# A change to a kernel

A Trainium2 kernel in raw Bass. Each change is traced through the code before it is run; then its result is given, and at the end why.

## The inputs

From the reference program:

~~~python
D_MODEL = 2048
BATCH = 1
SEQ = 256
DEPTH = 1
DEC_BATCH = 8
DEC_SEQ = 4
PAST_LEN = 2048
PAGE_SIZE = 128
MIX_WIDTH = D_MODEL
GLA_WIDTH = MIX_WIDTH // 2
GLA_HEADS = 4
GLA_DV = GLA_WIDTH // GLA_HEADS
GLA_DK = GLA_DV // 2
GLA_GATE_RANK = 16
GLA_TAU = 16.0
GLA_CHUNK = 16
MOBA_WIDTH = MIX_WIDTH - GLA_WIDTH
MOBA_HEADS = 8
MOBA_DH = MOBA_WIDTH // MOBA_HEADS
MOBA_BLOCK = 256
MOBA_TOPK = 3
MOBA_QBLOCK = 16
PEER_HEADS = 8
PEER_NKEYS = 128
PEER_EXPERTS = PEER_NKEYS * PEER_NKEYS
PEER_TOPK = 16
PEER_QDIM = 128
PEER_TOKEN_BLOCK = 128
PLE_DIM = 256
RMS_EPS = 1e-6
IN_WIDTHS = (GLA_HEADS * GLA_DK, GLA_HEADS * GLA_DK, GLA_WIDTH, GLA_WIDTH, GLA_GATE_RANK,
             MOBA_WIDTH, MOBA_WIDTH, MOBA_WIDTH)
IN_TOTAL = sum(IN_WIDTHS)
kernel_name = 'hymba_gla_moba_peer_decode_step'
_drawn_inputs = setup_inputs
def setup_inputs(seed: int = 0) -> dict:
    key = jax.random.key(seed)
    ks = jax.random.split(key, 24)
    n_pages = PAST_LEN // PAGE_SIZE
    n_used = DEC_BATCH * n_pages
    n_phys = n_used + (n_used + 3) // 4
    D = D_MODEL
    gla_k = GLA_HEADS * GLA_DK
    def nrm(k, shape, s=1.0):
        return s * jax.random.normal(k, shape, jnp.float32)
    return {
        'x_prompt': nrm(ks[0], (BATCH, SEQ, D)),
        'x_sample': nrm(ks[1], (DEC_BATCH, DEC_SEQ, D)),
        'cache_k': nrm(ks[2], (DEPTH, n_phys, PAGE_SIZE, MOBA_HEADS, MOBA_DH)),
        'cache_v': nrm(ks[3], (DEPTH, n_phys, PAGE_SIZE, MOBA_HEADS, MOBA_DH)),
        'state_gla': nrm(ks[4], (DEPTH, DEC_BATCH, GLA_HEADS, GLA_DK, GLA_DV)),
        'page_table': jax.random.permutation(ks[5], n_phys)[:n_used].reshape(DEC_BATCH, n_pages).astype(jnp.int32),
        'p_prompt': nrm(ks[6], (DEPTH, BATCH, SEQ, PLE_DIM)),
        'p_sample': nrm(ks[7], (DEPTH, DEC_BATCH, DEC_SEQ, PLE_DIM)),
        'g_mix': 1.0 + nrm(ks[8], (DEPTH, D), 0.1),
        'w_in': nrm(ks[9], (DEPTH, D, IN_TOTAL), D ** -0.5),
        'w_gate_up': nrm(ks[10], (DEPTH, GLA_GATE_RANK, gla_k), GLA_GATE_RANK ** -0.5),
        'b_gate': nrm(ks[11], (DEPTH, gla_k), 0.1),
        'g_gla_out': 1.0 + nrm(ks[12], (DEPTH, GLA_DV), 0.1),
        'w_out': nrm(ks[13], (DEPTH, MIX_WIDTH, D), MIX_WIDTH ** -0.5),
        'g_ffn': 1.0 + nrm(ks[14], (DEPTH, D), 0.1),
        'w_peer_q': nrm(ks[15], (DEPTH, D, PEER_HEADS * PEER_QDIM), D ** -0.5),
        'peer_sub_keys': nrm(ks[16], (DEPTH, PEER_HEADS, 2, PEER_NKEYS, PEER_QDIM // 2), (PEER_QDIM // 2) ** -0.5),
        'peer_u': nrm(ks[17], (DEPTH, PEER_EXPERTS, D), D ** -0.5),
        'peer_v': nrm(ks[18], (DEPTH, PEER_EXPERTS, D), PEER_HEADS ** -0.5),
        'w_ple_gate': nrm(ks[19], (DEPTH, D, D), D ** -0.5),
        'w_ple_proj': nrm(ks[20], (DEPTH, PLE_DIM, D), PLE_DIM ** -0.5),
        'g_final': 1.0 + nrm(ks[21], (D,), 0.1),
    }
def setup_inputs(seed=0):
    import zlib
    import numpy as np
    out = dict(_drawn_inputs(seed))
    spreads = {}
    factors = {}
    for name, (base, spread) in spreads.items():
        noise = np.random.default_rng([zlib.crc32(name.encode()), seed]).standard_normal(out[name].shape)
        drawn = base * np.exp(spread * noise) if base else spread * noise
        out[name] = __import__('jax').numpy.asarray(drawn.astype(out[name].dtype))
    for name, factor in factors.items():
        out[name] = (out[name] * factor).astype(out[name].dtype)
    return out
~~~

## The kernel

This version passes the check below. Parts that the changes do not touch are left out, as marked.

~~~python
from contextlib import ExitStack
import numpy as np
import concourse.bass as bass
from concourse import mybir
F32 = mybir.dt.float32
I32 = mybir.dt.int32
U32 = mybir.dt.uint32
ALU = mybir.AluOpType
ACT = mybir.ActivationFunctionType
AX = mybir.AxisListType
P = 128
D = 2048
KT = D // P
T = 256
DB, TQ = 8, 4
TS = DB * TQ
N = T + TS
# ... lines 18 to 20 left out
GH, GDK, GDV = 4, 128, 256
MH, DH = 8, 128
RANK = 16
PH, PK, PKEYS = 8, 16, 128
# ... lines 25 to 29 left out
LOW = -3e38
SCALE = float(DH) ** -0.5
QG, KG, RG, VG, QM, KM, VM = 0, 4, 8, 16, 24, 32, 40
# ... lines 33 to 39 stand in the diff
WS = WT + KT * RANK
UNITS = 8
# ... lines 42 to 49 left out
LEVELS = (1, 2, 3, 4, 5, 6, 7)
NCONST = 11
ZW = 32
class Link:
    def __init__(self, eng, sem):
        self.eng, self.sem, self.n, self.turn, self.per = eng, sem, 0, None, 0
# ... lines 56 to 62 left out
        self.turn, self.per, self.first = turn, per, self.n
# ... lines 64 to 66 left out
        self.turn = None
def program(nc, A, O):
    ctx = ExitStack()
    with ctx:
        def sb(name, shape, dt=F32):
            return ctx.enter_context(nc.sbuf_tensor(name, shape, dt))
        def sem(name):
            return ctx.enter_context(nc.semaphore(name))
        xT = sb("xT", [P, KT, N])
        aT = sb("aT", [P, KT, N])
        wring = sb("wring", [P, SLOTS, WS])
        big = sb("big", [P, 28160])
        ident = sb("ident", [P, P])
# ... lines 80 to 92 left out
        qe = sb("qe", [P, GH, TS])
        tokb = sb("tokb", [TS, DB])
        fold = sb("fold", [P, TS])
        proj = big[:, 0:NIN * N].rearrange("p (j n) -> p j n", n=N)
        vnat = big[:, NIN * N:NIN * N + 3 * D].rearrange("p (t c) -> p t c", c=D)
        kept = ([vnat[:, t, i * 512:(i + 1) * 512] for t in range(3) for i in range(2)] +
                [subk[:, :, :].rearrange("p h k -> p (h k)")[:, i * 512:(i + 1) * 512] for i in range(2)])
        flatx = xT[:, :, :].rearrange("p k n -> p (k n)")
# ... lines 101 to 115 stand in the diff
        vmflat = big[:, VM * N:VM * N + 2 * 1024]
        vpage = ([kflat[:, r * 1024:(r + 1) * 1024] for r in range(8)] + [vmflat[:, r * 1024:(r + 1) * 1024] for r in range(2)] +
                 [states[:, r, :] for r in (1, 2)])
        gstate = [kflat[:, i * 1024:(i + 1) * 1024] for i in range(2)]
        vb = [kflat[0:TS, (2 + i) * 1024:(3 + i) * 1024] for i in range(2)]
        kend = kflat[:, 4096:4096 + 3 * 512].rearrange("p (t c) -> p t c", c=512)
        kendT = kflat[:, 5632:5632 + GH * N].rearrange("p (h n) -> p h n", n=N)
# ... lines 123 to 216 left out
        wgu = st[:, 512:1024]
        ps = ctx.enter_context(nc.psum_tensor("ps", [P, 8, 512], F32))
        epsc = small[:, 20:21]
        def sems(text):
            return [sem(n) for n in text.split()]
        subk_in = sem("subk_in")
# ... lines 223 to 229 stand in the diff
        ones_set, eps_set, gmix_in, raw_set = sems("ones_set eps_set gmix_in raw_set")
        squares, sum_sq, roots, normed, y_ready = sems("squares sum_sq roots normed y_ready")
        sq_added, emb_mm, emb_out = sems("sq_added emb_mm emb_out")
        z_done, z_out, gate_mm, gate_out, loga_ln = sems("z_done z_out gate_mm gate_out loga_ln")
        vt_done, vt_out = sems("vt_done vt_out")
        exps_in, exps_out = sems("exps_in exps_out")
        lev_in, lev_mm, lev_out = sems("lev_in lev_mm lev_out")
        kend_in, kexp_out, kend_t, kend_out = sems("kend_in kexp_out kend_t kend_out")
        og_mm, og_out, gs_mm, gs_out = sems("og_mm og_out gs_mm gs_out")
        state_in = [sem(f"state_in{i}") for i in range(2)]
        state_out, states_gone, vb_done, state_mm, state_new = sems("state_out states_gone vb_done state_mm state_new")
        og_sq, og_ssum, og_rt, silu_done, og_done = sems("og_sq og_ssum og_rt silu_done og_done")
        pb_done, pq_mm, pq_s, pe_done, pp_done, pt_mm, pt_out, po_mm, po_out = sems(
            "pb_done pq_mm pq_s pe_done pp_done pt_mm pt_out po_mm po_out")
        k_in = [sem(f"k_in{i}") for i in range(4)]
        v_in = [sem(f"v_in{i}") for i in range(3)]
        k_free, v_free = sems("k_free v_free")
        kept_in, own_mm = sems("kept_in own_mm")
        qp_done, sc_out, sx_done, rden_done, pT_mm, pT_out, pv_done, so_out, sot_mm, sot_out, onat_out, onat_mm = sems(
            "qp_done sc_out sx_done rden_done pT_mm pT_out pv_done so_out sot_mm sot_out onat_out onat_mm")
        bsum_mm, sel_in, sel_mm, max_in, max_mm, top_in, top_mm, den_mm = sems(
            "bsum_mm sel_in sel_mm max_in max_mm top_in top_mm den_mm")
        query_mm, query_out, score_mm, score_out, cn_mm, cn_out = sems("query_mm query_out score_mm score_out cn_mm cn_out")
        u_in = [sem(f"u_in{k}") for k in range(UR)]
        vt_in = [sem(f"vt_in{k}") for k in range(VR)]
        top_done, exp_done, late_idx, u_read, gelu_done, coef_done = sems("top_done exp_done late_idx u_read gelu_done coef_done")
        diag_set, pe_units, yn_out, yt_mm, yt_out = sems("diag_set pe_units yn_out yt_mm yt_out")
        sig_done, gate_done, el_done, sqr_done, ssq_mm, tile_mm = sems("sig_done gate_done el_done sqr_done ssq_mm tile_mm")
        pass_in = [sem(f"pass_in{k}") for k in range(3)]
# ... lines 259 to 266 stand in the diff
        HS_OUT, HST_MM, HST_OUT, GATES_MM, GATES_OUT, HS_NEW, HS_SQ, SS_MM, SS_OUT, YS_READY = range(1, 11)
# ... lines 268 to 275 stand in the diff
        turns = NU // UNITS
        heads = 2 * PH
# ... lines 278 to 286 left out
        def _(sp):
# ... lines 288 to 292 left out
            sp.dma_start(gmix[:, :], A["g_mix"]).then_inc(gmix_in, 16)
            for k in range(SLOTS):
                sp.dma_start(wring[:, k, 0:WT], A["w_in"][k + NIN - NMO, :, :]).then_inc(w_in[k], 16)
            for dst, src in consts:
                sp.dma_start(dst, src).then_inc(const_in, 16)
            def weights(turn, width, src, first):
                for k in range(SLOTS):
                    sp.wait_ge(w_slots_free, (turn + first) * SLOTS + k + 1)
                    sp.dma_start(wring[:, k, 0:width], src[bass.ds(turn * SLOTS + k, 1), :, :]
                                 .rearrange("a p w -> p (a w)")).then_inc(w_in[k], 16)
            def k_pages(group, ring):
                for pg in range(4):
                    page = sp.value_load(pages[0:1, bass.ds(group * 4 + pg, 1)], min_val=0, max_val=n_pages - 1)
                    sp.dma_start(kpage[ring * 4 + pg],
                                 A["kT"][bass.ds(page, 1), :, :].rearrange("a p c -> p (a c)")).then_inc(k_in[ring], 16)
            def v_pages(group):
# ... lines 309 to 313 left out
                    sp.wait_ge(v_free, group - 2)
                for pg in range(4):
# ... lines 316 to 325 stand in the diff
                             .rearrange("a p w -> p (a w)")).then_inc(w_in[k], 16)
            moba_weights(1, 0)
# ... lines 328 to 340 left out
            for dst, src in ((sbias, "sbias"), (sown, "sown"), (rows, "rows"), (torows, "torows"), (alike, "alike"), (spread, "spread")):
                sp.dma_start(dst, A[src]).then_inc(attn_in, 16)
            with sp.Fori(2, NMO // SLOTS - 1) as i:
                for k in range(SLOTS):
                    for c in range(2):
                        if c:
                            moba_weights(i + 1, k)
                        sp.wait_ge(k_free, i * 8 + (2 * k + c - 15))
# ... lines 349 to 387 stand in the diff
            with sp.Fori(1, NOUT // SLOTS) as i:
                weights(i, WT, A["w_out"], W_OUT)
            for h in range(NPQ):
                if h < 2:
                    sp.wait_ge(w_slots_free, NMO + NOUT + h + 1)
                else:
                    sp.wait_ge(query_mm, h - 1)
                sp.dma_start(wring[:, h % 2, 0:WT], A["w_pq"][h, :, :]).then_inc(w_in[h % 2], 16)
# ... lines 396 to 398 left out
            sp.dma_start(pleT, A["pleT"]).then_inc(ple_in, 16)
            sp.wait_ge(top_done, tops.index(heads + PH - 1) + 1)
            for k in range(2):
                sp.dma_start(pnat[k], A["w_pp"][:, k, :]).then_inc(ple_in, 16)
            sp.dma_start(gfins, A["g_fins"]).then_inc(ple_in, 16)
            sp.dma_start(alike2, A["alike"]).then_inc(ple_in, 16)
# ... lines 405 to 481 left out
        def _(act):
# ... lines 483 to 493 left out
            def value_out(m):
# ... lines 495 to 497 left out
                act.activation(vnat[0:n, t, (2 * (m < 6) + q) * 512:(2 * (m < 6) + q + 1) * 512], ps[0:n, vbank[m], :], ACT.Copy).then_inc(vt_out, 1)
# ... lines 499 to 505 left out
            act.activation(zT, ps[:, 6, 0:N], ACT.Copy).then_inc(z_out, 1)
# ... lines 507 to 511 left out
            act.wait_ge(gate_out, GH)
            own(act.activation(ek, eq, ACT.Abs))
            own(act.activation(ek, ek, ACT.Exp, scale=-1.0))
            act.activation(ek, ek, ACT.Ln, bias=1.0).then_inc(loga_ln, 1)
            act.wait_ge(banks_free, 2 * SLOTS)
            with act.Fori(1, NMO // SLOTS) as i:
# ... lines 518 to 527 stand in the diff
                act.activation(sownp, sownp, ACT.Exp, bias=small[0:TS, 16:17], accum_out=small[0:TS, 19:20]).then_inc(sx_done, 1)
            def probabilities_out(b):
                act.wait_ge(pT_mm, b + 1)
# ... lines 531 to 544 stand in the diff
            act.activation(ebend[:, :, :], cumb[:, :, T + TQ - 1:N:TQ], ACT.Exp).then_inc(kexp_out, 1)
            def decays(m):
                n = N if m < 2 else T
                act.wait_ge(exps_in, m + 1)
                act.activation(eq[:, :, 0:n], dist_e[:, :, 0:n], ACT.Relu, scale=-1.0)
                own(act.activation(ek[:, :, 0:n], dist_e[:, :, 0:n], ACT.Relu))
                act.activation(eq[:, :, 0:n], eq[:, :, 0:n], ACT.Exp, scale=-1.0)
                act.activation(ek[:, :, 0:n], ek[:, :, 0:n], ACT.Exp, scale=-1.0).then_inc(exps_out, 1)
            def prompt_exps(h):
                s = h % 2
                if h >= 2:
                    act.wait_ge(pq_s, h - 1)
                act.activation(pbias[s], pdist, ACT.Copy, scale=2.0 ** (-8.0 * (h + 1) / MH)).then_inc(pb_done, 1)
                act.wait_ge(pq_s, h + 1)
                for q, (lo, n) in enumerate(((0, P), (P, 2 * P))):
                    act.activation(pprob[s][:, lo:lo + n], pprob[s][:, lo:lo + n], ACT.Exp, bias=small[:, 4 * s + q:4 * s + q + 1],
                                   accum_out=small[:, 8 + 4 * s + q:9 + 4 * s + q]).then_inc(pe_done, 1)
            def prompt_copies(h):
                act.wait_ge(pt_mm, h + 1)
# ... lines 564 to 570 stand in the diff
                    for t, (lo, n) in enumerate(TT):
                        act.wait_ge(kend_t, t + 1)
                        act.activation(kend[0:n, t, :], ps[0:n, 4 + t, :], ACT.Copy).then_inc(kend_out, 1)
# ... lines 574 to 580 stand in the diff
            for h in range(GH):
                act.wait_ge(og_ssum, h + 1)
                act.activation(ek[:, h, :], ps[:, 6 + h % 2, 0:N], ACT.Sqrt, bias=epsc, scale=1.0 / GDV).then_inc(og_rt, 1)
            root(2)
            act.wait_ge(gs_mm, 1)
            own(act.activation(gsp[:, 0:512], ps[:, 4, :], ACT.Copy))
            act.activation(gsp[:, 512:1024], ps[:, 5, :], ACT.Copy).then_inc(gs_out, 1)
            def query_copied(h):
                act.wait_ge(query_mm, h + 1)
                act.activation(qpT[:, h, :], ps[:, h % 2, 0:N], ACT.Copy).then_inc(query_out, 1)
            def scores_copied(h):
                act.wait_ge(score_mm, h + 1)
                for hf in range(2):
                    act.activation(scores01[:, h, :, hf, :], ps[:, 2 + 2 * (h % 2) + hf, 0:2 * P].rearrange("p (t k) -> p t k", k=P),
                                   ACT.Copy).then_inc(score_out, 1)
            def turned(t):
                for q in range(4):
                    act.wait_ge(cn_mm, 4 * t + q + 1)
                    act.activation(cnat[:, t, q * 512:(q + 1) * 512], ps[:, 4 + q, :], ACT.Copy).then_inc(cn_out, 1)
# ... lines 600 to 687 left out
            act.activation(hs, ps[:, 0, :], ACT.Copy).then_inc(sample_step, 1)
            act.wait_ge(sample_step, HST_MM)
            act.activation(hsT, ps[:, 1, :], ACT.Copy).then_inc(sample_step, 1)
# ... lines 691 to 694 left out
            act.wait_ge(sample_step, SS_MM)
            act.activation(ssum, ps[:, 1, 0:1], ACT.Sqrt, bias=epsc, scale=1.0 / D).then_inc(sample_step, 1)
# ... lines 697 to 703 stand in the diff
                pe.matmul(ps[:, 7, 0:N], ones[:, :], rstd[:, :], start=True, stop=True).then_inc(sum_sq, 1)
            def tiles(i, first, rhs, normed_first=None):
                for k in range(SLOTS):
                    pe.wait_ge(w_in[k], (i + first + 1) * 16)
# ... lines 708 to 713 left out
                    mm.then_inc(w_slots_free, 1)
            for k in range(SLOTS):
# ... lines 716 to 718 left out
                pe.wait_ge(w_in[k], 16)
# ... lines 720 to 726 left out
            for kt in range(KT):
                c = kt % 4
                mm = pe.matmul(ps[c * ZW:(c + 1) * ZW, 6, 0:N], wz[:, kt, :], aT[:, kt, :], start=(kt < 4), stop=(kt >= KT - 4),
                               tile_position=(0, c * ZW), skip_group_check=True)
# ... lines 731 to 760 left out
            def turn_value(m):
                t, q = (m % 6) // 2, m % 2
                lo, n = TT[t]
                if m >= 4:
                    pe.wait_ge(vt_out, m - 3)
                for f in range(4):
                    mm = pe.transpose(ps[0:n, vbank[m], f * P:(f + 1) * P], proj[:, (VM if m < 6 else VG) + 4 * q + f, lo:lo + n], ident[:, :])
                mm.then_inc(vt_done, 1)
# ... lines 769 to 772 left out
            def own_scores(b):
                pe.wait_ge(qp_done, DB + b + 1)
                if b:
                    pe.wait_ge(pT_out, 2 * b)
                for h in range(MH):
                    mm = pe.matmul(ps[0:TS, 5, 2 * TS:3 * TS], qpad[:, h * TS:(h + 1) * TS], proj[:, KM + h, T:N], start=(h == 0), stop=(h == MH - 1))
                mm.then_inc(own_mm, 1)
            def block_sums(b):
                pe.wait_ge(kept_in, b + 3)
                if b:
                    pe.wait_ge(rden_done, b)
                for a in range(2):
                    mm = pe.matmul(ps[0:TS, 2, a:NBLK:2], rowpair[a], psums[:, b * NG:(b + 1) * NG], start=True, stop=True)
                mm.then_inc(bsum_mm, 1)
            def masks_back(b):
                pe.wait_ge(sel_in, b + 1)
                for a in range(2):
                    mm = pe.matmul(ps[:, 2, 0:NG], torows[:, a * P:(a + 1) * P], s8[:, 40 + a:48:2], start=(a == 0), stop=(a == 1))
                mm.then_inc(sel_mm, 1)
            def row_maxima(b):
                pe.wait_ge(max_in, b + 1)
                for j in range(4):
                    mm = pe.matmul(ps[0:TS, 2, j:j + 1], rowof[j], psum8[:, 4:5], start=True, stop=True)
                mm.then_inc(max_mm, 1)
            def maximum_back(b):
                pe.wait_ge(top_in, b + 1)
                pe.matmul(ps[:, 2, 0:1], torows[:, 2 * P:3 * P], s8[:, 48:49], start=True, stop=True).then_inc(top_mm, 1)
            def turn(b):
                pe.wait_ge(sx_done, 2 * b + 2)
                then_plain(pe)
                for g in range(NG):
                    pe.transpose(ps[:, 4, g * P:(g + 1) * P], kept[b][:, g * PAGE:(g + 1) * PAGE], ident[:, :])
# ... lines 805 to 817 stand in the diff
            def values(b, g):
                if g == 0:
                    pe.wait_ge(pT_out, 2 * b + 2)
                    if b:
                        pe.wait_ge(so_out, 2 * b)
                pe.wait_ge(v_in[(4 * b + g) % 3], ((4 * b + g) // 3 + 1) * 64)
                for c in range(2):
                    for j in range(4):
                        mm = pe.matmul(ps[j * TS:(j + 1) * TS, 6 + c, :], sprobT[:, g * P + j * TS:g * P + (j + 1) * TS],
                                       vpage[4 * ((4 * b + g) % 3) + j][:, c * 512:(c + 1) * 512], start=(g == 0), stop=(g == NG - 1 and j != 2 + c),
                                       tile_position=(0, j * TS))
                mm.then_inc(v_free, 1)
                if g == NG - 1:
                    for c in range(2):
                        j = 2 + c
                        mm = pe.matmul(ps[j * TS:(j + 1) * TS, 6 + c, :], sownT, vnat[0:TS, 2, 1024 + c * 512:1024 + (c + 1) * 512],
                                       start=False, stop=True, tile_position=(0, j * TS))
                    mm.then_inc(pv_done, 1)
            def own_heads(b):
                pe.wait_ge(so_out, 2 * b + 2)
                for c in range(2):
# ... lines 839 to 881 stand in the diff
                               start=True, stop=True)
            mm.then_inc(onat_mm, 1)
            pe.wait_ge(sot_out, 1)
            def level(m):
                pe.wait_ge(lev_in, m + 1)
                q_, k_ = (qs, ks) if m else (proj[:, QG:QG + 4, :], proj[:, KG:KG + 4, :])
# ... lines 888 to 895 left out
                if m <= 2:
                    for h in range(GH):
                        mm = pe.matmul(ps[0:TS, 2, h * TS:(h + 1) * TS], k_[:, h, T:N], q_[:, h, T:N], start=True, stop=True)
                mm.then_inc(lev_mm, 1)
            def request_state(b):
                pe.wait_ge(state_in[b % 2], (b // 2 + 1) * 16)
# ... lines 902 to 910 stand in the diff
                mm.then_inc(state_mm, 1)
            def prompt_scores(h):
                if h:
                    pe.wait_ge(pq_s, h)
                pe.matmul(ps[:, 6, 0:P], proj[:, QM + h, 0:P], proj[:, KM + h, 0:P], start=True, stop=True)
                pe.matmul(ps[:, 6, P:3 * P], proj[:, QM + h, P:T], proj[:, KM + h, 0:T], start=True, stop=True).then_inc(pq_mm, 1)
            def prompt_values(h):
# ... lines 918 to 923 left out
                mm.then_inc(pt_mm, 1)
# ... lines 925 to 932 left out
            for t, (lo, n) in enumerate(TT):
                for h in range(GH):
                    mm = pe.transpose(ps[0:n, 4 + t, h * P:(h + 1) * P], kendT[:, h, lo:lo + n], ident[:, :])
# ... lines 936 to 947 stand in the diff
                h, c = j // 2, j % 2
                if j >= 2:
                    pe.wait_ge(og_out, j - 1)
                bank = 4 + j % 2
                v0, v1, v2 = (vnat[0:n, t, h * GDV + c * P:h * GDV + (c + 1) * P] for t, (_, n) in enumerate(TT))
                pe.matmul(ps[:, bank, T:N], v2, gatt_s[:, h * TS:(h + 1) * TS], start=True, stop=True)
                pe.matmul(ps[:, bank, 0:P], v0, gatt[:, h * P:(h + 1) * P], start=True, stop=True)
                pe.matmul(ps[:, bank, P:T], v0, gatt_top[:, h * P:(h + 1) * P], start=True, stop=False)
                pe.matmul(ps[:, bank, P:T], v1, gatt[:, 512 + h * P:512 + (h + 1) * P], start=False, stop=True).then_inc(og_mm, 1)
            pe.wait_ge(po_out, MH)
# ... lines 958 to 1046 left out
            def embedding(m):
# ... lines 1048 to 1052 left out
                bank = 1 + m % 3
# ... lines 1054 to 1137 left out
        def _(dve):
# ... lines 1139 to 1169 left out
            for lo in (0, P):
                for h in range(GH):
                    ins = dve.tensor_tensor_scan(cumb[:, h, lo:lo + P], ones[:, :], dist_e[:, h, lo:lo + P],
# ... lines 1173 to 1186 left out
            def keep_scores(b):
                dve.wait_ge(k_free, (b + 1) * NG)
                bank = ps[:, 4 + b % 2, :]
# ... lines 1190 to 1246 left out
            dve.tensor_copy(proj[:, OT + 8:OT + 16, T:N], ps[:, 2, 0:MH * TS].rearrange("p (h t) -> p h t", t=TS)).then_inc(sot_out, 1)
            for h in range(GH):
                dve.tensor_scalar(kendT[:, h, 0:T], cumb[:, h, 0:T], -1.0, cumb[:, h, T - 1:T], ALU.mult, ALU.add)
# ... lines 1250 to 1256 stand in the diff
                B = 2 << m
                n = N if m < 2 else T
                blocks = lambda a: a.rearrange("p (c x) -> p c x", x=B)
                for h in range(GH):
                    src = blocks(cumb[:, h, 0:n])
                    ins = dve.tensor_tensor(blocks(dist_e[:, h, 0:n]), src, src[:, :, B // 2 - 1:B // 2].broadcast_to([P, n // B, B]), ALU.subtract)
                ins.then_inc(exps_in, 1)
            def decayed(m):
# ... lines 1265 to 1267 left out
                dve.tensor_tensor(ks[:, :, 0:n], proj[:, KG:KG + 4, 0:n], ek[:, :, 0:n], ALU.mult).then_inc(lev_in, 1)
                dve.wait_ge(lev_in, m + 2)
            def add_level(m):
                dve.wait_ge(lev_mm, m + 1)
                if m == len(LEVELS) + 1:
                    dve.tensor_copy(gatt_top, ps[:, 0, :]).then_inc(lev_out, 1)
# ... lines 1274 to 1279 left out
                for c, n, w, to, tmp in parts:
                    mk = mask[0:n, 0:w].rearrange("p (o t) -> p o t", o=1).broadcast_to([n, GH, w])
                    ins = dve.tensor_tensor(v(tmp if m else to, w), v(ps[0:n, c, 0:GH * w], w), mk, ALU.mult)
                own(ins)
                if m:
                    for c, n, w, to, tmp in parts:
                        ins = dve.tensor_tensor(to, to, tmp, ALU.add)
# ... lines 1287 to 1296 stand in the diff
                                                   in1=ps[:, 4 + h // 2, (h % 2) * GDV:(h % 2 + 1) * GDV], op0=ALU.mult, op1=ALU.add)
                ins.then_inc(state_new, 1)
            def prompt_scores(h):
# ... lines 1300 to 1302 left out
                if h >= 2:
                    dve.wait_ge(pt_mm, h - 1)
                own(dve.scalar_tensor_tensor(out=pprob[s], in0=ps[:, 6, 0:384], scalar=SCALE, in1=pbias[s], op0=ALU.mult, op1=ALU.add))
                dve.tensor_reduce(small[:, 4 * s:4 * s + 1], pprob[s][:, 0:P], AX.X, ALU.max, negate=True)
                dve.tensor_reduce(small[:, 4 * s + 1:4 * s + 2], pprob[s][:, P:3 * P], AX.X, ALU.max, negate=True).then_inc(pq_s, 1)
            def prompt_probabilities(h):
                s = h % 2
                dve.wait_ge(pe_done, 2 * h + 2)
                own(dve.reciprocal(small[:, 8 + 4 * s:10 + 4 * s], small[:, 8 + 4 * s:10 + 4 * s]))
                dve.tensor_scalar(pprob[s][:, 0:P], pprob[s][:, 0:P], small[:, 8 + 4 * s:9 + 4 * s], None, ALU.mult)
# ... lines 1313 to 1319 stand in the diff
                own_values(m)
                if m:
# ... lines 1322 to 1325 left out
                add_level(m)
                decayed(m)
# ... lines 1328 to 1335 stand in the diff
                if j == 0:
                    dve.wait_ge(state_new, DB)
                dve.tensor_copy(o_[:, 0:T], b_[:, 0:T])
                dve.tensor_tensor(o_[:, T:N], o_[:, T:N], b_[:, T:N], ALU.add).then_inc(og_out, 1)
            dve.wait_ge(silu_done, 1)
            for h in range(GH):
                dve.wait_ge(og_rt, h + 1)
                own(dve.reciprocal(ek[:, h, :], ek[:, h, :]))
                for j in (2 * h, 2 * h + 1):
                    ins = dve.scalar_tensor_tensor(out=proj[:, OT + j, :], in0=proj[:, OT + j, :], scalar=ggla[:, j % 2:j % 2 + 1],
                                                   in1=ek[:, h, :], op0=ALU.mult, op1=ALU.mult)
                own(ins)
                for j in (2 * h, 2 * h + 1):
                    dve.tensor_tensor(proj[:, OT + j, :], proj[:, OT + j, :], proj[:, RG + j, :], ALU.mult).then_inc(og_done, 1)
            for j in range(16):
                ins = dve.memset(iota16[:, j:j + 1], float(j))
# ... lines 1352 to 1365 left out
            def top16(lists, values, index):
                for r in range(2):
                    at = slice(8 * r, 8 * r + 8)
                    for l, x in enumerate(lists):
                        ins = dve.max(values[l][:, at], x)
                    own(ins)
                    then_plain(dve)
                    for l, x in enumerate(lists):
                        ins = dve.max_index(index[l][:, at], values[l][:, at], x)
                    own(ins)
                    then_plain(dve)
                    if r == 0:
                        for l, x in enumerate(lists):
                            ins = dve.match_replace(x, values[l][:, at], x, LOW)
# ... lines 1380 to 1387 left out
            def top_pairs(head):
# ... lines 1389 to 1399 left out
                for s in range(2):
                    ins = dve.tensor_tensor(onehot[:, s], iota16.rearrange("p (o i) -> p o i", o=1).broadcast_to([P, 16, 16]),
                                            posf[:, s].rearrange("p (k o) -> p k o", o=1).broadcast_to([P, 16, 16]), ALU.is_equal)
                own(ins)
                for s in range(2):
                    ins = dve.tensor_tensor(onehot[:, s], onehot[:, s], halff[:, s].rearrange("p (o i) -> p o i", o=1).broadcast_to([P, 16, 16]), ALU.mult)
# ... lines 1406 to 1425 left out
            def quarters(x):
                for g in range(1, 4):
                    part = slice(TS * g, TS * g + TS)
                    ins = dve.tensor_copy(x[part, 2 * P:2 * P + TS], x[part, 2 * P + TS * g:2 * P + TS * g + TS])
                return ins
            def add_back(t):
                lo, n = TT[t]
                dve.wait_ge(yt_mm, t + 1)
                for q in range(4):
                    x_ = xT[:, 4 * q:4 * q + 4, lo:lo + n]
                    ins = dve.tensor_tensor(x_, x_, ps[:, 4 * (t % 2) + q, :].rearrange("p (k n) -> p k n", n=P)[:, :, 0:n], ALU.add)
# ... lines 1437 to 1441 left out
            for i in range(heads):
                j0 = i * PK
                more, rest = i + 1 < heads, 1 <= i <= PH
# ... lines 1445 to 1525 left out
def _weight_tiles(w):
    r, c = w.shape
    return w.reshape(r // P, P, c // P, P).transpose(2, 1, 0, 3).reshape(c // P, P, -1)
def _features(x):
    return x.T.reshape(-1, P, x.shape[0]).transpose(1, 0, 2)
def _constants():
# ... lines 1532 to 1542 left out
    tok = np.arange(TS)
    own = [np.where((tok // TQ == b) & (tok % TQ <= row_q), row_slope * (tok % TQ - row_q), NEG) for b in range(DB)]
    f = lambda a: np.ascontiguousarray(a, dtype=np.float32)
    return {
        "ident": f(np.eye(P)),
        "masks": f(np.stack(masks, 1)),
        "pdist": f(np.concatenate([dist[0][:, 0:P], dist[1]], 1)),
        "sbias": f(past),
        "sown": f(np.stack(own, 1)),
        "rows": f(np.concatenate(pair + page, 1)),
        "torows": f(np.concatenate([pair[0].T, pair[1].T, of_query.T], 1)),
# ... lines 1554 to 1559 stand in the diff
    import concourse.bacc as bacc
    from concourse.bass_utils import run_bass_kernel_spmd
    x = {k: np.asarray(v) for k, v in inputs.items()}
    w_in = x["w_in"][0]
    c = np.cumsum([0, 512, 512, 1024, 1024, RANK, 1024, 1024, 1024])
    col = lambda i: w_in[:, c[i]:c[i + 1]]
    gain = lambda g: g.reshape(-1, P).T
    tokens = np.concatenate([x["x_prompt"].reshape(T, D), x["x_sample"].reshape(TS, D)])
    ple = np.concatenate([x["p_prompt"].reshape(T, PLE), x["p_sample"].reshape(TS, PLE)])
# ... lines 1569 to 1575 stand in the diff
        "g_mix": gain(x["g_mix"][0]),
        "g_ffn": gain(x["g_ffn"][0]),
        "g_fin": gain(x["g_final"]),
        "g_gla": gain(x["g_gla_out"][0]),
        "w_out": _weight_tiles(x["w_out"][0]),
        "w_pq": _weight_tiles(x["w_peer_q"][0]),
# ... lines 1582 to 1597 left out
    A = {k[3:]: nc.dram_tensor(k, v.shape, mybir.dt.from_np(v.dtype), kind="ExternalInput").ap() for k, v in arrays.items()}
# ... lines 1599 to 1609 left out
~~~

## The check

Each version is built for the chip and then run in the instruction-level simulator with its race detector on. The run must end, and the outputs must be finite and agree with the reference within bounds. A version can fail by a data race, a semaphore race, a deadlock, NaN or inf, wrong values, a read of memory that it has not written, or a refusal by the build. The simulator fills memory that was never written with NaN and refuses most reads of bytes that still belong to an earlier tile.

## Change 1, to the kernel above

~~~diff
--- before.py
+++ after.py
@@ -33,7 +33,8 @@
 OT = VG
 NIN = 48
 NMO = 24
-GT3 = (NIN - NMO) // DB
+NGL = NIN - NMO
+LATE_TILES = 6
 NOUT, NPQ, NPLE = 16, 8, 16
 SLOTS = 4
 WT = KT * P
@@ -101,15 +102,20 @@
         flata = aT[:, :, :].rearrange("p k n -> p (k n)")
         chunk = [r[:, i * GH * N:(i + 1) * GH * N].rearrange("p (h n) -> p h n", n=N)
                  for r in (flatx, flata) for i in range(4)]
-        cumb, dist_e, eq, ek, qs, ks = chunk[0:6]
+        cumb, dist_e, eq, ek = chunk[0:4]
+        late23 = wring[:, 2:SLOTS, :].rearrange("p s w -> p (s w)")
+        qs, ks = (late23[:, i * GH * N:(i + 1) * GH * N].rearrange("p (h n) -> p h n", n=N) for i in range(2))
         osq = flatx[:, 0:8 * N].rearrange("p (j n) -> p j n", n=N)
         st = states[:, :, :].rearrange("p s c -> p (s c)")
         gatt, gatt_s, gatt_top = st[:, 0:1024], st[0:TS, 1024:1152], st[:, 1152:1664]
         gtmp, gtmp_s = st[:, 1664:2688], st[0:TS, 2688:2816]
         gsp = st[:, 1024:2048]
-        pdist = flata[:, 2304:2688]
-        pbias = [flata[:, 2688 + i * 384:3072 + i * 384] for i in range(2)]
-        pprob = [flata[:, 3456 + i * 384:3840 + i * 384] for i in range(2)]
+        pdist = late23[:, 2304:2688]
+        pbias = [late23[:, 2688 + i * 384:3072 + i * 384] for i in range(2)]
+        pprob = [late23[:, 3456 + i * 384:3840 + i * 384] for i in range(2)]
+        ofrequest = late23[:, 4224:4224 + DB * TS]
+        qeb = [st[:, 2816 + i * P:2816 + (i + 1) * P] for i in range(2)]
+        snat = st[:, 2816:3072]
         kflat = big[:, NIN * N + 3 * D:NIN * N + 3 * D + 8 * 1024]
         kpage = ([big[:, r * 1024:(r + 1) * 1024] for r in range(6)] + [states[:, r, :] for r in (1, 2)] +
                  [kflat[:, r * 1024:(r + 1) * 1024] for r in range(8)])
@@ -223,7 +229,8 @@
         const_in, x_again, late_in, ple_in = sems("const_in x_again late_in ple_in")
         x_in = [sem(f"x_in{q}") for q in range(4)]
         sums_done, attn_in, gproj_free, gbank_free = sems("sums_done attn_in gproj_free gbank_free")
-        gproj_in = [sem(f"gproj_in{j}") for j in range(GT3)]
+        gproj_in = [sem(f"gproj_in{j}") for j in range(2)]
+        snat_out, snat_mm = sems("snat_out snat_mm")
         w_in = [sem(f"w_in{k}") for k in range(SLOTS)]
         w_slots_free = sem("w_slots_free")
         banks_free = sem("banks_free")
@@ -259,8 +266,8 @@
         wple_in = ([(pass_in[p % 3], 16 * (p // 3 + 1)) for p in range(8)] +
                    [(w_in[k], (NMO + NOUT) // SLOTS * 16 + (64 if k < 2 else 0) + 16) for k in range(SLOTS)] +
                    [(x_in[k], 32) for k in range(4)])
-        again_in = [sem(f"again_in{k}") for k in range(2)] + gproj_in
-        again_at = [16, 16] + [DB * 16 + 16] * GT3
+        again_in = [sem(f"again_in{k}") for k in range(3)] + gproj_in
+        again_at = [16] * 3 + [NGL // 2 * 16 + 16] * 2
         sq_summed = sem("sq_summed")
         sample_step = sem("sample_step")
         dve_own, act_own, stored, kv_stored, waits_over = sems("dve_own act_own stored kv_stored waits_over")
@@ -268,8 +275,9 @@
         block = ctx.enter_context(nc.Block())
         TT = [(0, P), (P, P), (T, TS)]
         NG = NPG // 4
-        vbank = (0, 1, 2, 3, 0, 1, 0, 3, 4, 5, 0, 3)
-        gbank = (3, 0)
+        vbank = (0, 1, 2, 3, 0, 1, 4, 5, 3, 0, 4, 5)
+        gbank = [(3, 0)[n % 2] for n in range(NGL - LATE_TILES)] + [2] * LATE_TILES
+        place = [n if n < 8 else VG + n - 8 if n < 16 else RG + n - 16 for n in range(NGL)]
         W_OUT, W_PQ = NMO // SLOTS, (NMO + NOUT) // SLOTS
         n_pages = A["kT"].shape[0]
         tile_of = lambda j: min(j // P, 2)
@@ -316,10 +324,12 @@
                     page = sp.value_load(pages[0:1, group * 4 + pg:group * 4 + pg + 1], min_val=0, max_val=n_pages - 1)
                     sp.dma_start(vpage[(group % 3) * 4 + pg],
                                  A["v"][bass.ds(page, 1), :, :].rearrange("a p c -> p (a c)")).then_inc(v_in[group % 3], 16)
-            def gla_weights(b, j):
-                sp.wait_ge(gproj_free, b * GT3 + j + 1)
-                sp.dma_start(wring[:, j, 0:WT], A["w_in"][bass.ds(b * GT3 + j, 1), :, :]
-                             .rearrange("a p w -> p (a w)")).then_inc(gproj_in[j], 16)
+            def gla_weights(n):
+                if n < 2:
+                    sp.wait_ge(w_slots_free, NMO + n + 1)
+                else:
+                    sp.wait_ge(gproj_free, n - 1)
+                sp.dma_start(wring[:, n % 2, 0:WT], A["w_in"][n, :, :]).then_inc(gproj_in[n % 2], 16)
             def moba_weights(i, k):
                 sp.wait_ge(w_slots_free, i * SLOTS + k + 1)
                 sp.dma_start(wring[:, k, 0:WT], A["w_in"][bass.ds(i * SLOTS + k + NIN - NMO, 1), :, :]
@@ -349,39 +359,45 @@
                         k_pages(i * 8 + (2 * k + c - 12), (2 * k + c) % 4)
             for k in range(SLOTS):
                 for c in range(2):
-                    if c and k < GT3:
-                        sp.wait_ge(w_slots_free, NMO + k + 1)
-                        gla_weights(0, k)
+                    if c and k < 2:
+                        gla_weights(k)
                     if k < 2:
                         sp.wait_ge(k_free, 24 + 2 * k + c + 1)
                         k_pages(28 + 2 * k + c, (2 * k + c) % 4)
             v_pages(0)
             v_pages(1)
             v_pages(2)
-            for j in range(GT3):
-                gla_weights(1, j)
+            gla_weights(2)
+            gla_weights(3)
+            sp.wait_ge(w_slots_free, NMO + SLOTS)
+            sp.dma_start(pdist, A["pdist"]).then_inc(late_in, 16)
+            sp.dma_start(ofrequest, A["ofrequest"]).then_inc(late_in, 16)
             sp.wait_ge(vt_out, 6)
             for t, (lo, n) in enumerate(TT):
                 sp.dma_start(O["v_new"][lo:lo + n, :], vnat[0:n, t, 1024:2048]).then_inc(kv_stored, 16)
             sp.dma_start(O["k_new"], proj[:, KM:KM + MH, :]).then_inc(kv_stored, 16)
             for b in range(DB):
                 v_pages(4 * b + 3)
-                if b + 2 < DB:
-                    gla_weights(b + 2, 0)
+                gla_weights(2 * b + 4)
                 if b + 1 < DB:
                     v_pages(4 * b + 4)
                     v_pages(4 * b + 5)
-                if b + 2 < DB:
-                    gla_weights(b + 2, 1)
+                gla_weights(2 * b + 5)
                 if b + 1 < DB:
                     v_pages(4 * b + 6)
-                if b + 2 < DB:
-                    gla_weights(b + 2, 2)
-            sp.wait_ge(gproj_free, NIN - NMO + GT3)
-            sp.dma_start(pdist, A["pdist"]).then_inc(late_in, 16)
             sp.wait_ge(pT_mm, DB)
             sp.dma_start(subk[:, :, :], A["subk"]).then_inc(subk_in, 16)
-            weights(0, WT, A["w_out"], W_OUT)
+            for n in range(NGL - LATE_TILES + 2, NGL):
+                gla_weights(n)
+            for k in range(SLOTS):
+                if k < 2:
+                    sp.wait_ge(gproj_free, NGL - 1 + k)
+                if k == 2:
+                    sp.wait_ge(lev_mm, len(LEVELS) + 2)
+                    sp.wait_ge(pt_mm, MH)
+                    sp.wait_ge(pq_s, MH)
+                    sp.wait_ge(vb_done, DB)
+                sp.dma_start(wring[:, k, 0:WT], A["w_out"][k, :, :]).then_inc(w_in[k], 16)
             sp.wait_ge(kv_stored, 16 * 4)
             sp.wait_ge(og_done, 8)
             sp.dma_start(xT[:, :, :], A["xT"]).then_inc(x_again, 16)
@@ -518,10 +534,9 @@
                 copy_out(i, 0, proj[:, NIN - NMO:NIN, :])
             for m in range(6):
                 value_out(m)
-            def gla_out(b, j):
-                act.wait_ge(gproj_free, b * GT3 + j + 1 + GT3)
-                act.activation(proj[:, bass.ds(b * GT3 + j, 1), :].rearrange("p a n -> p (a n)"), ps[:, gbank[(b * GT3 + j) % 2], 0:N],
-                               ACT.Copy).then_inc(gbank_free, 1)
+            def gla_out(n):
+                act.wait_ge(gproj_free, n + 1)
+                act.activation(proj[:, place[n], :], ps[:, gbank[n], 0:N], ACT.Copy).then_inc(gbank_free, 1)
             def probabilities(b):
                 act.wait_ge(sc_out, b + 1)
                 act.activation(kept[b], kept[b], ACT.Exp, bias=small[:, 16:17], accum_out=small[:, 17:18]).then_inc(sx_done, 1)
@@ -531,14 +546,14 @@
                 act.activation(sprobT, ps[:, 4, :], ACT.Copy).then_inc(pT_out, 1)
                 act.activation(sownT, ps[0:TS, 5, 0:TS], ACT.Copy).then_inc(pT_out, 1)
             for b in range(DB):
-                gla_out(b, 0)
-                gla_out(b, 1)
+                gla_out(2 * b)
+                gla_out(2 * b + 1)
                 probabilities(b)
                 probabilities_out(b)
-                gla_out(b, 2)
+            gla_out(2 * DB)
+            gla_out(2 * DB + 1)
             for m in range(6, 12):
                 value_out(m)
-            act.activation(proj[:, RG:RG + 8, :], proj[:, RG:RG + 8, :], ACT.Silu).then_inc(silu_done, 1)
             act.wait_ge(kend_in, 1)
             act.activation(kendT, kendT, ACT.Exp).then_inc(kexp_out, 1)
             act.activation(qe[:, :, :], cumb[:, :, T:N], ACT.Exp).then_inc(kexp_out, 1)
@@ -564,7 +579,7 @@
                 act.activation(pprobT[h % 2], ps[:, 7, 0:384], ACT.Copy).then_inc(pt_out, 1)
                 act.wait_ge(po_mm, h + 1)
                 act.activation(proj[:, OT + 8 + h, 0:T], ps[:, 7, 0:T], ACT.Copy).then_inc(po_out, 1)
-            act.wait_ge(late_in, 16)
+            act.wait_ge(late_in, 32)
             for m in range(len(LEVELS) + 1):
                 decays(m)
                 if m == 0:
@@ -574,7 +589,11 @@
                 prompt_exps(m)
                 if m:
                     prompt_copies(m - 1)
+                if m >= MH - LATE_TILES:
+                    gla_out(2 * MH + m)
             prompt_copies(MH - 1)
+            act.wait_ge(gbank_free, 2 + NGL)
+            act.activation(proj[:, RG:RG + 8, :], proj[:, RG:RG + 8, :], ACT.Silu).then_inc(silu_done, 1)
             for h in range(GH):
                 act.wait_ge(og_out, 2 * h + 2)
                 act.activation(osq[:, 2 * h:2 * h + 2, :], proj[:, OT + 2 * h:OT + 2 * h + 2, :], ACT.Square).then_inc(og_sq, 1)
@@ -697,7 +716,7 @@
         @block.tensor
         def _(pe):
             for s_, n in ((w_slots_free, SLOTS), (banks_free, SLOTS), (kept_in, 2),
-                          (gproj_free, GT3), (gbank_free, 2)):
+                          (gbank_free, 2)):
                 pe.sem_inc(s_, n)
             def sum_squares(n):
                 pe.wait_ge(sq_added, n)
@@ -805,13 +824,16 @@
                 pe.transpose(ps[0:TS, 5, 0:TS], sownp, ident[0:TS, 0:TS]).then_inc(pT_mm, 1)
                 pe.matmul(ps[:, 2, 0:1], alike, small[:, 17:18], start=True, stop=False)
                 pe.matmul(ps[:, 2, 0:1], torows[:, 2 * P:3 * P], small[0:TS, 19:20], start=False, stop=True).then_inc(den_mm, 1)
-            def gla_tile(b, j, second):
+            def gla_tile(n, second):
                 if not second:
-                    pe.wait_ge(gproj_in[j], (b + 1) * 16)
-                    pe.wait_ge(gbank_free, b * GT3 + j + 1)
-                bank = gbank[(b * GT3 + j) % 2]
+                    pe.wait_ge(gproj_in[n % 2], (n // 2 + 1) * 16)
+                    if n < NGL - LATE_TILES:
+                        pe.wait_ge(gbank_free, n + 1)
+                    else:
+                        pe.wait_ge(gbank_free, n + 2)
+                        pe.wait_ge(lev_out, 3)
                 for kt in range(KT // 2 * second, KT // 2 * (1 + second)):
-                    mm = pe.matmul(ps[:, bank, 0:N], wring[:, j, kt * P:(kt + 1) * P], aT[:, kt, :],
+                    mm = pe.matmul(ps[:, gbank[n], 0:N], wring[:, n % 2, kt * P:(kt + 1) * P], aT[:, kt, :],
                                    start=(kt == 0), stop=(kt == KT - 1))
                 if second:
                     mm.then_inc(gproj_free, 1)
@@ -839,43 +861,41 @@
                     mm = pe.matmul(ps[c * TS:(c + 1) * TS, 1, :], spread[:, 28 - b * TQ:60 - b * TQ], so[:, c * 512:(c + 1) * 512],
                                    start=(b == 0), stop=(b == DB - 1), tile_position=(0, c * TS), skip_group_check=True)
                 mm.then_inc(sot_mm, 1)
-            for b in range(-1, DB - 1):
+            for b in range(-1, DB):
                 nxt = b + 1
-                gla_tile(nxt, 0, 0)
-                own_scores(nxt)
-                block_sums(nxt)
+                more = nxt < DB
+                gla_tile(2 * nxt, 0)
+                if more:
+                    own_scores(nxt)
+                    block_sums(nxt)
+                if b >= 1:
+                    own_heads(b - 1)
                 if b >= 0:
                     values(b, 0)
-                gla_tile(nxt, 0, 1)
-                masks_back(nxt)
+                gla_tile(2 * nxt, 1)
+                if more:
+                    masks_back(nxt)
                 if b >= 0:
                     values(b, 1)
-                gla_tile(nxt, 1, 0)
-                row_maxima(nxt)
+                gla_tile(2 * nxt + 1, 0)
+                if more:
+                    row_maxima(nxt)
                 if b >= 0:
                     values(b, 2)
-                gla_tile(nxt, 1, 1)
-                maximum_back(nxt)
+                gla_tile(2 * nxt + 1, 1)
+                if more:
+                    maximum_back(nxt)
                 if b >= 0:
                     values(b, 3)
-                gla_tile(nxt, 2, 0)
-                turn(nxt)
-                if b >= 0:
-                    own_heads(b)
-                gla_tile(nxt, 2, 1)
-            values(DB - 1, 0)
-            values(DB - 1, 1)
-            pe.wait_ge(gbank_free, 2 + NIN - NMO)
+                if more:
+                    turn(nxt)
+            pe.wait_ge(gbank_free, 2 + NGL - LATE_TILES)
             pe.wait_ge(pT_out, 2 * DB)
-            turn_value(6)
-            turn_value(7)
-            values(DB - 1, 2)
-            turn_value(8)
-            turn_value(9)
-            values(DB - 1, 3)
+            for m in range(6, 10):
+                turn_value(m)
+            own_heads(DB - 1)
             turn_value(10)
             turn_value(11)
-            own_heads(DB - 1)
             pe.wait_ge(onat_out, 1)
             for h in range(MH):
                 mm = pe.matmul(ps[:, 2, h * TS:(h + 1) * TS], onat[:, (h % 4) * DH:(h % 4 + 1) * DH], ident[0:2 * TS, (h // 4) * TS:(h // 4 + 1) * TS],
@@ -902,9 +922,9 @@
                 pe.wait_ge(vb_done, b + 1)
                 if b:
                     pe.wait_ge(state_new, b)
-                for j in range(8):
-                    pe.matmul(ps[:, 3, j * TQ:(j + 1) * TQ], gstate[b % 2][:, (j // 2) * GDV + (j % 2) * P:(j // 2) * GDV + (j % 2 + 1) * P],
-                              qe[:, j // 2, b * TQ:(b + 1) * TQ], start=True, stop=True)
+                for h in range(GH):
+                    pe.matmul(ps[h * TS:(h + 1) * TS, 3, 0:GDV], qeb[b % 2][:, h * TS:(h + 1) * TS], gstate[b % 2][:, h * GDV:(h + 1) * GDV],
+                              start=(b == 0), stop=(b == DB - 1), tile_position=(0, h * TS), skip_group_check=True)
                 for h in range(GH):
                     mm = pe.matmul(ps[:, 4 + h // 2, (h % 2) * GDV:(h % 2 + 1) * GDV], kend[0:TS, 2, h * P:(h + 1) * P],
                                    vb[b % 2][:, h * GDV:(h + 1) * GDV], start=True, stop=True)
@@ -936,12 +956,21 @@
                 mm.then_inc(kend_t, 1)
             pe.wait_ge(kend_out, 3)
             for m in range(len(LEVELS) + 1):
+                tile = 2 * MH + m if m >= MH - LATE_TILES else None
                 prompt_scores(m)
+                if tile:
+                    gla_tile(tile, 0)
                 request_state(m)
                 if m:
                     prompt_values(m - 1)
+                if tile:
+                    gla_tile(tile, 1)
                 level(m + 1)
             prompt_values(MH - 1)
+            pe.wait_ge(snat_out, 1)
+            for c in range(2):
+                mm = pe.transpose(ps[:, 3, 256 + c * P:256 + (c + 1) * P], snat[:, c * P:(c + 1) * P], ident[:, :])
+            mm.then_inc(snat_mm, 1)
             pe.wait_ge(state_new, DB)
             pe.wait_ge(lev_out, len(LEVELS) + 2)
             for j in range(8):
@@ -1250,7 +1279,7 @@
                 b_ = cumb[:, h, T:N].rearrange("p (b x) -> p b x", x=TQ)
                 ins = dve.tensor_tensor(kendT[:, h, T:N].rearrange("p (b x) -> p b x", x=TQ), b_[:, :, TQ - 1:TQ].broadcast_to([P, DB, TQ]), b_, ALU.subtract)
             ins.then_inc(kend_in, 1)
-            dve.wait_ge(gbank_free, 2 + NIN - NMO)
+            dve.wait_ge(gbank_free, 2 + NGL - LATE_TILES)
             dve.tensor_scalar(proj[:, QG:QG + 4, :], proj[:, QG:QG + 4, :], float(GDK) ** -0.5, None, ALU.mult).then_inc(lev_in, 1)
             dve.wait_ge(lev_in, 1)
             def distances(m):
@@ -1287,10 +1316,12 @@
                     own(ins)
                 dve.sem_inc(lev_out, 1)
             def own_values(b):
-                dve.tensor_scalar(vb[b % 2], vnat[0:TS, 2, 0:1024], tokb[:, b:b + 1], None, ALU.mult).then_inc(vb_done, 1)
+                dve.tensor_scalar(vb[b % 2], vnat[0:TS, 2, 0:1024], tokb[:, b:b + 1], None, ALU.mult)
+                dve.tensor_tensor(qeb[b % 2].rearrange("p (h t) -> p h t", t=TS), qe[:, :, :],
+                                  ofrequest[:, b * TS:(b + 1) * TS].rearrange("p (o t) -> p o t", o=1).broadcast_to([P, GH, TS]),
+                                  ALU.mult).then_inc(vb_done, 1)
             def request_state(b):
                 dve.wait_ge(state_mm, b + 1)
-                dve.tensor_copy(proj[:, OT:OT + 8, T + b * TQ:T + (b + 1) * TQ], ps[:, 3, 0:8 * TQ].rearrange("p (j t) -> p j t", t=TQ))
                 for h in range(GH):
                     s_ = gstate[b % 2][:, h * GDV:(h + 1) * GDV]
                     ins = dve.scalar_tensor_tensor(out=s_, in0=s_, scalar=ebend[:, h, b:b + 1],
@@ -1313,7 +1344,8 @@
                 dve.tensor_scalar(pprob[s][:, P:3 * P], pprob[s][:, P:3 * P], small[:, 9 + 4 * s:10 + 4 * s], None, ALU.mult).then_inc(pp_done, 1)
             distances(0)
             dve.wait_ge(kexp_out, 3)
-            dve.tensor_tensor(qe[:, :, :], qe[:, :, :], proj[:, QG:QG + 4, T:N], ALU.mult)
+            dve.wait_ge(late_in, 32)
+            own(dve.tensor_tensor(qe[:, :, :], qe[:, :, :], proj[:, QG:QG + 4, T:N], ALU.mult))
             dve.tensor_tensor(kendT, kendT, proj[:, KG:KG + 4, :], ALU.mult).then_inc(kend_in, 1)
             dve.wait_ge(vt_out, 12)
             for m in range(len(LEVELS) + 1):
@@ -1328,8 +1360,13 @@
                 if m < len(LEVELS):
                     distances(m + 1)
             request_state(DB - 1)
+            dve.tensor_copy(snat, ps[:, 3, 0:GDV]).then_inc(snat_out, 1)
             prompt_probabilities(MH - 1)
             add_level(len(LEVELS) + 1)
+            dve.wait_ge(snat_mm, 1)
+            for c in range(2):
+                ins = dve.tensor_copy(proj[:, OT + c:OT + 8:2, T:N], ps[:, 3, 256 + c * P:256 + (c + 1) * P].rearrange("p (h t) -> p h t", t=TS))
+            own(ins)
             for j in range(8):
                 o_, b_ = proj[:, OT + j, :], ps[:, 4 + j % 2, 0:N]
                 dve.wait_ge(og_mm, j + 1)
@@ -1554,6 +1591,7 @@
         "alike": f(row % TS == row.T % TS),
         "tokb": f(tok[:, None] // TQ == np.arange(DB)),
         "spread": f(np.concatenate([np.arange(60) == 28 + row % TQ, row % TS // TQ == np.arange(MH)], 1)),
+        "ofrequest": f(np.tile((tok[None, :] // TQ == np.arange(DB)[:, None]).reshape(1, -1), (P, 1))),
         "fold": f(np.arange(P)[:, None] % TS == tok),
     }
 def kernel(**inputs):
@@ -1569,7 +1607,7 @@
     arrays = {
         "xT": _features(tokens),
         "pleT": _features(ple),
-        "w_in": _weight_tiles(np.concatenate([col(0), col(1), col(3), col(2), col(5), col(6), col(7)], 1)),
+        "w_in": _weight_tiles(np.concatenate([col(0), col(1), col(2), col(3), col(5), col(6), col(7)], 1)),
         "w_z": np.pad(col(4).reshape(KT, P, RANK).transpose(1, 0, 2), ((0, 0), (0, 0), (0, ZW - RANK))),
         "w_gu": np.tile(np.pad(x["w_gate_up"][0], ((0, ZW - RANK), (0, 0))), (4, 1)),
         "b_gate": gain(x["b_gate"][0]),
~~~

### Trace

1. Hunks in order.
   - Constants: `NGL` = 24, `LATE_TILES` = 6.
   - Views: `qs`, `ks`, `pdist`, `pbias`, `pprob` move from `flata` into `late23` (ring slots 2 and 3). `ofrequest`, `qeb` and `snat` are new.
   - Semaphores: two `gproj_in`, three `again_in`, `snat_out` and `snat_mm`.
   - Tables: `vbank`, `gbank`, `place`.
   - SP: `gla_weights(n)` on slots 0 and 1, earlier `late_in` loads, explicit waits before `w_out`.
   - ACT: `gla_out(n)`, late Silu.
   - PE: no initial `gproj_free`, new tile schedule, later `own_heads`, state product accumulated in bank 3, late tiles in bank 2, snat transposes.
   - DVE: `qeb` product, `snat` copy, two copies into `proj`.
   - Host: `ofrequest`, `w_in` column order.

2. Sizes. WS = 2048 + 256 = 2304, so `late23` has 4608 columns. `qs` and `ks` take 0:2304, `pdist` 2304:2688, `pbias` 2688:3456, `pprob` 3456:4224 and `ofrequest` 4224:4480. All fit, disjoint. `flatx` has 16*288 = 4608 columns, exactly `chunk[0:4]`. `qeb` is 2816:2944 and 2944:3072, beginning where `gtmp_s` ends.

3. Is the column order consistent? Widths 2 and 3 are V and R. New tiles 8..15 are V and `place` gives VG+0..7 = 16..23; tiles 16..23 are R and go to 8..15. Consistent.

4. Weight slots. Tiles 0 and 1 wait `w_slots_free` 25 and 26: initial 4 plus 21 and 22 tiles, the last use of slots 0 and 1. Tile 2 waits `gproj_free` 1 (tile 0 done, initial value now 0). Tile 23 waits 22, so tile 21 is done. Arrivals: PE waits (n//2+1)*16, up to 192 for 22 and 23. The later reuse waits 12*16+16 = 208, which matches `again_at`; that list still has five entries.

5. Output banks. Tile n < 18 waits `gbank_free` n+1: with initial 2, output n-2 is copied, the previous user of the bank. Tile 18 waits 20 (outputs 0..17); tile 19 waits 21 (output 18), right for a single bank 2. ACT waits `gproj_free` n+1, incremented only by second halves.

6. Does the SP order deadlock? At b = 3: `v_pages(15)` needs values(3,0); `gla_weights(10)` needs tile 8, finished right after values(3,0). Groups 16 and 17 need values(3,1) and (3,2); the latter needs group 14, sent at b = 2. `gla_weights(11)` needs tile 9, before values(3,3). At b = 7, tiles 18 and 19 need tiles 16 and 17, which PE runs with nxt = 8. At b = -1 tiles 0 and 1 need no V page. No cycle.

7. `own_heads(b-1)` now follows `block_sums(b+1)`. It waits `so_out` 2b, and `values(b, 0)` just after it waits for that same count, so no stronger wait is introduced. It still precedes the values whose `pv_done` lets `so` be rewritten.

8. `vbank` 6..11 = 4, 5, 3, 0, 4, 5. Banks 4 and 5 were last read by the probability copies, covered by `pT_out` 16; 3 and 0 by `gbank_free` 20. m = 10 waits `vt_out` 7, so m = 6 is out; m = 11 waits 8. The kend transposes reuse 4 and 5: the second `kend_in` follows `kexp_out` 3, which ACT reaches after all value copies. The wait before level(0) on bank 0 is left out; the old table used bank 0 even later, for m = 10.

9. Who frees slots 2 and 3 for the late data? SP waits `w_slots_free` 28 before `pdist` and `ofrequest`. ACT and DVE both wait `late_in` 32. DVE writes `qs` and `ks` after `gbank_free` 20, whose increments depend on PE work beyond the last MoBA tile. Unprinted views in slot 3 cannot be checked.

10. Are they still read when `w_out` arrives? Slots 0 and 1 wait `gproj_free` 23 and 24, tiles 22 and 23. Slot 2 waits `lev_mm` 9 (levels 0..8), `pt_mm` 8, `pq_s` 8 and `vb_done` 8: the last readers of `qs`/`ks`, `pprob`, `pbias` and `ofrequest`. `pdist` is read before `pb_done`, which precedes `pq_s`. Slot 3 follows on the same issuer.

11. Late tiles: at m = 2, tile 18 waits `lev_out` 3. Could that hang? level(2) was issued at m = 1. DVE at m = 2 needs state_mm 2, `pq_mm` 3 and `pt_mm` 1, all issued by PE before this wait, and ACT needs only DVE for `prompt_exps(2)`. `add_level(2)` therefore completes. Bank 2 is written by levels 0..2 only, so its split group stays intact. Tile 23 waits 25, output 22, which ACT copies at the end of m = 6 after `prompt_copies(5)`. PE has issued those inputs. `aT` stays live, since the printed level buffers left it.

12. `qeb`: qe is written under `own(...)`, then multiplied by a mask broadcast to [128, 4, 32]. All operands are SBUF. Overwriting `qeb[b % 2]` at b follows DVE's `state_mm` b-1 wait, issued the iteration before, covering the read at b-2. `vb_done` sits on the second product, after the `vb` product on the same engine.

13. Bank 3 accumulation: head h writes partitions 32h..32h+31, its own quadrant, with start only at b = 0. The Trainium skill's PSUM page says the clear covers bank times written quadrants, so the four groups do not disturb one another. No printed matmul touches bank 3 in between. Each request's mask zeroes other columns, so the sum is the right query rows.

14. `snat` overlays both `qeb`; the copy follows `state_mm` 8, after all reads. PE waits `snat_out` before transposing into columns 256:512, and DVE waits `snat_mm`. `OT + c:OT + 8:2` gives 16+c+2h, four tiles by 32 columns, the old layout. `own(ins)` precedes the adds. PE's `prompt_values(7)` needs a DVE product issued after `snat_out`, so no cycle.

15. Silu waits `gbank_free` 26, all 24 outputs, and DVE waits `silu_done` before reading RG.

16. Weighing: no fault found in printed lines. The riskiest access is the `w_out` load over `late23`, closed by `lev_mm`, `pt_mm`, `pq_s` and `vb_done`; next is bank 2 reuse, closed by `pe.wait_ge(lev_out, 3)`. Residual doubt lies in unprinted buffers. The forecast is a pass.

Verdict before the run: it passes the check (chance of passing: 82 in 100).

### Result

The version passed the check. It also gave the right result on a Trainium2 chip.

## Why change 1 passed

A near version failed with a data race:

~~~text
PsumBankConflict: PSUM bank conflict (core 0): DVE READ(ps) and the earlier PE WRITE(ps) both use PSUM bank 2, partitions 0-31, and nothing orders them: the earlier instruction is PE instruction #2337 and engine DVE is only synchronized with PE instructions through #2329.
Prior Instruction I-9461 :  PE Matmult out=[dt.float32@ps_set+1024:[[4096, 128], [1, 288]]] in=[dt.float32@aT_set+2016:[[4608, 128], [1, 288]], dt.float32@wring_set+896:[[9216, 128], [1, 128]]] start_tensor_calc=False stop_tensor_calc=False tile_size=(128, 128) tile_position=(0, 0) 
[cut]
~~~

From that version to this one:

~~~diff
--- before.py
+++ after.py
@@ -832,4 +832,5 @@
                     else:
                         pe.wait_ge(gbank_free, n + 2)
+                        pe.wait_ge(lev_out, 3)
                 for kt in range(KT // 2 * second, KT // 2 * (1 + second)):
                     mm = pe.matmul(ps[:, gbank[n], 0:N], wring[:, n % 2, kt * P:(kt + 1) * P], aT[:, kt, :],
~~~

The place most easily broken is bank 2. `level(m)` with `m <= 2` writes the request scores into `ps[0:TS, 2, ...]`, `add_level(m)` reads them on DVE and then does `dve.sem_inc(lev_out, 1)`, and `gbank` sends tiles 18 to 23 to bank 2 as well. Tile 18 is issued at m = 2, after `level(2)` from m = 1. Its `gbank_free` 20 counts initial 2 plus ACT copies of tiles 0 to 17. `prompt_scores(2)` waits only `pq_s` 2, from DVE's pass m = 1. Neither shows that DVE has read level 2; `pe.wait_ge(lev_out, 3)` does.

The near version lacks only that line. Its message names a PE matmul at `ps_set+1024`, column 0 of bank 2, 288 wide, with `aT_set+2016` (7 × 288) and `wring_set+896` (7 × 128): kt = 7 of an even tile in slot 0, ending a first half. That is likely tile 18, against likely the level 2 read; the printed part of the message names no DVE instruction. DVE was synchronised only through #2329, before #2337.

The Trainium skill's PSUM page states the rule: two engines on one bank and quadrant must be ordered, as nothing arbitrates. The checker applies it to partitions 0-31. The near version on a chip: not run.

The trace in hindsight. The forecast was right. Step 11 decided it: `lev_out` 3 is the third `add_level`, so levels 0 to 2 are read before tile 18 writes bank 2, and the products DVE needs are issued before the wait. Step 11 treated the line mainly as a hang risk; step 16 named it as the guard of bank 2, ranking it second to the `w_out` load. Recounted: 20 and 21 for tiles 18 and 19, 25 for tile 23, 208 for the later reuse, `lev_mm` 9. Steps 8, 9 and 11 rested partly on left-out lines: the wait before level 0 on bank 0, other views in slot 3, and the DVE order within a pass. The passing run settles these doubts for the checker; the chip's right result found no harm from them.

To carry over. When matmul tiles are moved into a PSUM bank that another phase uses, check a wait that covers the last reader from every engine: a counter of one engine's copies (`gbank_free`, ACT) says nothing of another engine's reads (`lev_out`, DVE) that the copying engine had not itself waited for.
